# A change to a kernel

A Trainium2 kernel in Tile for eight cores. Each change is traced through the code before it is run; then its result is given, and at the end why.

## The inputs

From the reference program:

~~~python
D_MODEL = 1024
BATCH = 1
SEQ = 512
DEPTH = 2
HEAD_DIM = 64
N_HEADS_A = D_MODEL // HEAD_DIM // 2
N_GROUPS_B = D_MODEL // HEAD_DIM // 2
WIDTH_A = N_HEADS_A * HEAD_DIM
WIDTH_B = N_GROUPS_B * HEAD_DIM
MIX_WIDTH = WIDTH_A + WIDTH_B
MIX_IN_WIDTH = 3 * WIDTH_A + 2 * WIDTH_B
DILATED_PATTERNS = ((128, 1), (512, 4), (2048, 16))
SGU_CHUNK = 128
RWKV_HEADS = D_MODEL // HEAD_DIM
D_DECAY_LORA = 64
D_AAA_LORA = 64
D_MV_LORA = 32
D_GATE_LORA = 160
RWKV_GN_EPS = 64e-5
N_EXPERTS = 16
N_EXPERT_GROUPS = 4
EXPERTS_PER_GROUP = N_EXPERTS // N_EXPERT_GROUPS
TOP_K = 2
D_EXPERT = 256
N_EVEN = (DEPTH + 1) // 2
N_ODD = DEPTH // 2
RMS_EPS = 1e-6
kernel_name = 'hybrid_dilated_sgu_rwkv7_grouped_moe'
~~~

The reference program's inputs, by name, type and shape, before any split over the cores:

~~~text
x: bfloat16 [1, 512, 1024]
c: bfloat16 [1, 1024]
ada_w: bfloat16 [2, 2, 1024, 3072]
ada_b: bfloat16 [2, 2, 3072]
mix_w_in: bfloat16 [1, 1024, 2560]
mix_w_out: bfloat16 [1, 1024, 1024]
sgu_norm_g: bfloat16 [1, 512]
sgu_w: bfloat16 [1, 8, 128, 128]
sgu_b: bfloat16 [1, 8, 128]
rwkv_mu: bfloat16 [1, 6, 1024]
rwkv_w_rkv: bfloat16 [1, 3, 1024, 1024]
rwkv_w_o: bfloat16 [1, 1024, 1024]
rwkv_w0: bfloat16 [1, 1024]
rwkv_w1: bfloat16 [1, 1024, 64]
rwkv_w2: bfloat16 [1, 64, 1024]
rwkv_a0: bfloat16 [1, 1024]
rwkv_a1: bfloat16 [1, 1024, 64]
rwkv_a2: bfloat16 [1, 64, 1024]
rwkv_v0: bfloat16 [0, 1024]
rwkv_v1: bfloat16 [0, 1024, 32]
rwkv_v2: bfloat16 [0, 32, 1024]
rwkv_g1: bfloat16 [1, 1024, 160]
rwkv_g2: bfloat16 [1, 160, 1024]
rwkv_k_k: bfloat16 [1, 1024]
rwkv_k_a: bfloat16 [1, 1024]
rwkv_r_k: bfloat16 [1, 16, 64]
rwkv_ln_w: bfloat16 [1, 1024]
rwkv_ln_b: bfloat16 [1, 1024]
router_w: bfloat16 [1024, 16]
router_b: bfloat16 [16]
moe_w1: bfloat16 [2, 16, 1024, 256]
moe_w3: bfloat16 [2, 16, 1024, 256]
moe_w2: bfloat16 [2, 16, 256, 1024]
final_norm_g: bfloat16 [1024]
~~~

## The kernel

This version passes the check below. Parts that the changes do not touch are left out, as marked.

~~~python
import contextlib
from concourse import mybir
import concourse.bass as bass
BF = mybir.dt.bfloat16
F16 = mybir.dt.float16
F32 = mybir.dt.float32
I32 = mybir.dt.int32
ACT = mybir.ActivationFunctionType
ALU = mybir.AluOpType
AX = mybir.AxisListType
GROUPS = [list(range(8))]
ALL = ("core_a", "core_b", "hbm")
def input_shard_spec():
    return {
        "ada_w": (None, None, None, ALL),
        "ada_b": (None, None, ALL),
        "sgu_norm_g": (None, ALL),
        "sgu_w": (None, ALL, None, None),
        "sgu_b": (None, ALL, None),
        "rwkv_w_rkv": (None, None, None, ALL),
        "rwkv_w0": (None, ALL),
        "rwkv_w2": (None, None, ALL),
# ... lines 23 to 34 left out
def kernel(tc, ins, outs):
    nc = tc.nc
    out = outs[0]
    pids = {"v": nc.vector.partition_id(), "s": nc.sync.partition_id()}
    order = tc.manual_schedule()
    with order, tc.sbuf_pool(name="sb", bufs=1) as sb, tc.psum_pool(name="ps", bufs=7) as pp, tc.psum_pool(name="pw", bufs=1) as pw:
        Kernel(tc, nc, ins, out, sb, pp, pw, pids).run()
class Kernel:
    def __init__(self, tc, nc, ins, out, sb, pp, pw, pid):
        self.tc, self.nc, self.ins, self.out, self.sb, self.pp, self.pid = tc, nc, ins, out, sb, pp, pid
        self.cur = sb
        self.pw = pw
        self.mod = {}
        self.moew = {}
        self.adaw = {}
    def T(self, name, shape, dt=F16, tag=None):
        return self.cur.tile(shape, dt, name=name, tag=tag or name)
    def TP(self, name, shape, dt=F16, tag=None):
        return self.sb.tile(shape, dt, name=name, tag=tag or name)
    @contextlib.contextmanager
    def scope(self, name):
        with self.tc.sbuf_pool(name=name, bufs=1, reuse_waits="tile") as pool:
            self.cur = pool
            yield
        self.cur = self.sb
    def PS(self, name, shape, dt=F32):
        return self.pp.tile(shape, dt, name=name, tag="ps")
    def coll(self, dst, src, **kw):
        tc = self.tc
        with tc.collective(replica_groups=GROUPS, shared_outs=[dst], sems=1) as cc:
            n = cc.remote_dma_broadcast_einops(dst, src, remote_sem=cc.sems[0], **kw)
            cc.wait_inc(cc.sems[0], n, acquire=[dst])
    def load(self, dst, src, after=None):
        d = self.nc.sync.dma_start(out=dst, in_=src)
        if after is not None:
            info = mybir.DependencyInfo(mybir.DependencyClass.Sync, mybir.DependencyReason.DATA)
            self.tc.add_manual_dep(d.ins, after.ins.name, info, reason="prefetch behind an exchange")
        return d
    def warm(self, n, on=None, width=512):
        w = self.pw.tile([128, 512], F32, name="warm", tag="warm")
        for i in range(n):
            src = self.zero16[:, :width]
            if on is not None and i == 0:
                src = on
            self.nc.tensor.matmul(w[:, : src.shape[-1]], self.id16[:], src, start=True, stop=True)
    def consts0(self):
        nc, T = self.nc, self.T
# ... lines 82 to 84 left out
        D = T("dist", [128, 128], F32)
# ... lines 86 to 92 left out
        self.eps = self.TP("eps", [128, 4], F32)
# ... lines 94 to 99 left out
        self.zero16 = self.TP("zero16", [128, 512], F16)
        g.memset(self.zero16[:], 0.0)
        self.id16 = self.TP("id16", [128, 128], F16)
# ... lines 103 to 106 left out
    def consts(self):
        nc, T = self.nc, self.T
# ... lines 109 to 125 left out
        CS = T("CS", [128, 4, 128], F16)
# ... lines 127 to 136 left out
        T, D, le, g = self.T, self.D, self.le, self.nc.gpsimd
# ... lines 138 to 148 left out
        self.bdb16 = self.TP("bdb16", [128, 128], BF)
# ... lines 150 to 161 left out
        self.SUP = self.TP("SUP", [128, 64], F32)
        self.idp = self.TP("idp", [128, 64], F16)
# ... lines 164 to 169 left out
    def attention_bias(self):
        T, v, CS = self.T, self.nc.vector, self.CS
        self.BT = T("BT", [128, 512], F16)
        self.BS = T("BS", [128, 512], F16)
        v.tensor_scalar(self.BT[:], self.CT[:].rearrange("p a b -> p (a b)"), 0.0, -30000.0, ALU.is_equal, ALU.mult)
        v.tensor_scalar(self.BS[:], CS[:].rearrange("p a b -> p (a b)"), 0.0, -30000.0, ALU.is_equal, ALU.mult)
    def load_ada(self, l, s, after=None):
        t = self.TP("adaw%d%d" % (l, s), [128, 8, 384], BF, tag="adaw%d" % s)
        self.load(t[:], self.ins["ada_w"][l, s].rearrange("(p k) n -> p k n", k=8), after)
        self.adaw[l, s] = t
    def load_moe13(self, l, e, after=None):
        ins = self.ins
        if e == 0:
            self.moew[l] = [self.TP("w%d_%d" % (i, l), sh, BF, tag="mw%d" % i) for i, sh in ((1, [128, 2, 8, 256]), (3, [128, 2, 8, 256]), (2, [128, 2, 2, 1024]))]
        w1, w3, w2 = self.moew[l]
        self.load(w1[:, e], ins["moe_w1"][l, e].rearrange("(k p) n -> p k n", p=128), after)
        self.load(w3[:, e], ins["moe_w3"][l, e].rearrange("(k p) n -> p k n", p=128), after)
    def load_moe2(self, l, after=None):
        for e in range(2):
            self.load(self.moew[l][2][:, e], self.ins["moe_w2"][l, e].rearrange("(m p) c -> p m c", p=128), after)
    def loads0(self):
        T, ins, load = self.T, self.ins, self.load
        self.c_b = self.TP("c_b", [128, 8], BF)
        load(self.c_b[:], ins["c"][0].rearrange("(p k) -> p k", k=8))
        self.load_ada(0, 0)
        self.adab = T("adab", [12, 128], BF)
        load(self.adab[:], ins["ada_b"].rearrange("l s (j p) -> (l s j) p", p=128))
        self.xt = T("xt", [128, 4, 1024], BF)
        for b in range(4):
            load(self.xt[:, b, :], ins["x"][0, b * 128 : (b + 1) * 128, :])
    def load_win(self, after):
        self.win = self.T("win", [128, 8, 5, 64], BF)
        for i, seg in enumerate((0, 3, 1, 2, 4)):
            self.load(self.win[:, :, i, :], self.ins["mix_w_in"][0, :, bass.ds(self.pid["s"] * 64 + 512 * seg, 64)].rearrange("(k p) c -> p k c", p=128), after)
    def loads01(self, after):
        T, ins = self.T, self.ins
        def load(d, s_):
            self.load(d, s_, after)
# ... lines 208 to 224 left out
    def loads02(self, after):
        ins = self.ins
        def load(d, s_):
            self.load(d, s_, after)
        self.load_moe13(0, 1, after)
        vec = self.vec
        load(vec[0:48, :], ins["rwkv_mu"][0].rearrange("i (k p) -> (i k) p", p=128))
        load(vec[48:56, :], ins["final_norm_g"].rearrange("(k p) -> k p", p=128))
        for i, n in enumerate(["rwkv_w0", "rwkv_a0", "rwkv_k_k", "rwkv_k_a", "rwkv_ln_w", "rwkv_ln_b"]):
            load(vec[68 + i : 69 + i, :], ins[n][0:1])
        load(vec[74:75, :], ins["rwkv_r_k"].rearrange("a h n -> a (h n)"))
    def load_wout(self, i, after):
        wo = self.ins["mix_w_out"][0, 512 * i : 512 * i + 512].rearrange("(r p) c -> p r c", p=64)
        self.load(self.wout[64 * i : 64 * i + 64], wo, after)
    def load_wrkv(self, i, after):
        if i == 0:
            self.wrkv = self.TP("wrkv", [128, 3, 8, 128], BF)
        self.load(self.wrkv[:, i], self.ins["rwkv_w_rkv"][0, i].rearrange("(k p) n -> p k n", p=128), after)
    def loads_lora(self, after):
        ins, load = self.ins, self.load
# ... lines 245 to 255 left out
    def load_wo(self, after):
        self.wo = self.TP("wo", [128, 8, 1024], BF, tag="wproj")
        self.load(self.wo[:], self.ins["rwkv_w_o"][0].rearrange("(k p) c -> p k c", p=128), after)
    def ada_cols(self, sets, name, extra=0):
        nc, T = self.nc, self.T
        n = len(sets)
        ps = self.PS("ps_ada" + name, [128, 3 * n])
        for i, ls in enumerate(sets):
            for j in range(3):
                for k in range(8):
                    nc.tensor.matmul(ps[:, 3 * i + j : 3 * i + j + 1], self.adaw[ls][:, k, j * 128 : (j + 1) * 128],
                                     self.ca[:, k : k + 1], start=k == 0, stop=k == 7)
        mine = self.TP("ada_m" + name, [128, 3 * n + extra], F32)
        i0 = 2 * sets[0][0] + sets[0][1]
        self.ada_mine = nc.vector.tensor_tensor(mine[:, 0 : 3 * n], ps[:], self.adabT[:, 3 * i0 : 3 * (i0 + n)], ALU.add)
        return mine
    def ada_gather(self, mine, name):
        n = mine.shape[-1]
        every = self.TP("ada_e" + name, [128, 8, n], F32)
        self.coll(every[:], mine[:], repeat="R p f -> S p R f")
        return every
    def ada_part(self, sets, name):
        return self.ada_gather(self.ada_cols(sets, name), name)
    def ada_take(self, sets, every):
        nc = self.nc
        for i, ls in enumerate(sets):
            m = self.TP("mod%d%d" % ls, [128, 24], F32)
            nc.vector.tensor_copy(m[:].rearrange("p (r j) -> p r j", j=3), every[:, :, 3 * i : 3 * i + 3])
            nc.vector.tensor_scalar(m[:, 8:16], m[:, 8:16], 1.0, None, ALU.add)
            self.mod[ls] = m
    def squares(self, cs, ts, ps_ms, first, last):
        nc = self.nc
        nc.scalar.activation(self.sq[:, cs, ts], self.X[:, cs, ts], ACT.Square)
        for k in range(cs.start, cs.stop):
            nc.tensor.matmul(ps_ms, self.avg_b[:], self.sq[:, k, ts], start=first and k == cs.start, stop=last and k == cs.stop - 1)
    def rsqrt(self, out, in_, eps, scale=1.0, tmp=None):
        a = self.nc.scalar
        tmp = out if tmp is None else tmp
        a.activation(tmp, in_, ACT.Ln, bias=eps, scale=scale)
        a.activation(out, tmp, ACT.Exp, scale=-0.5)
    def table(self):
        self.nc.scalar.preload_act_table_set("natural_log_exp_and_others")
    def sigmoid(self, out, in_, tmp):
        nc = self.nc
        nc.scalar.activation(tmp, in_, ACT.Exp, scale=-1.0)
        nc.vector.tensor_scalar(tmp, tmp, 1.0, None, ALU.add)
        nc.vector.reciprocal(out, tmp)
    def shift16(self, ls):
        s = self.TP("shift%d%d" % ls, [128, 8], F16)
        self.nc.vector.tensor_copy(s[:], self.mod[ls][:, 0:8])
        return s
    def mixer0(self):
        nc, T, PS = self.nc, self.T, self.PS
        pe, v, a, g = nc.tensor, nc.vector, nc.scalar, nc.gpsimd
        W = self.win
        h0 = self.h0
        ps_qu = PS("ps_qu", [128, 512])
        ps_k = PS("ps_k", [64, 512])
# ... lines 314 to 318 left out
        def vz(t):
            for k in range(8):
                pe.matmul(ps_vz[:, t], h0[:, k, t * 128 : (t + 1) * 128], W[:, k, 3:5, :], start=k == 0, stop=k == 7)
# ... lines 322 to 362 left out
        P = []
# ... lines 364 to 412 left out
        sh = self.sh0 = self.shift16((0, 1))
        self.router_scale((0, 1))
        self.router_shift((0, 1))
        self.bias = [self.biases(sh, 0, 0)]
        self.warm(2)
        self.project(o_all, self.wout, (0, 0), (0, 1), sh, lambda i: None, 0)
    def router_scale(self, nxt):
        self.rws = self.TP("rws", [128, 8, 16], F32)
        self.nc.vector.tensor_tensor(self.rws[:], self.rw32[:], self.mod[nxt][:, 8:16].unsqueeze(2).to_broadcast([128, 8, 16]), ALU.mult)
    def router_shift(self, nxt):
        pe, v = self.nc.tensor, self.nc.vector
        m = self.mod[nxt]
        ps = self.PS("ps_rc", [64, 16])
        for k in range(8):
            pe.matmul(ps[:], m[:, k : k + 1].to_broadcast([128, 64]), self.rw32[:, k, :], start=k == 0, stop=k == 7)
        self.rc = self.TP("rt_c", [64, 16], F32)
        v.tensor_copy(self.rc[:], ps[:])
        return self.rc
    def project(self, o_all, w, ls, nxt, sh, then, l):
        nc, T, PS = self.nc, self.T, self.PS
        pe, v, a, g = nc.tensor, nc.vector, nc.scalar, nc.gpsimd
        m = self.mod[ls]
        scale = self.mod[nxt][:, 8:16]
        self.sq = self.TP("sq", [128, 8, 64], BF)
# ... lines 437 to 469 left out
        H = self.TP("Hm", [128, 8, 8, 64], F16)
# ... lines 471 to 489 left out
        if l == 0:
# ... lines 491 to 493 left out
            v.tensor_scalar(self.oneka[:], self.vecT[:, 71:72], -1.0, 1.0, ALU.mult, ALU.add)
    def biases(self, sh, l, e):
        pe, v = self.nc.tensor, self.nc.vector
        w1, w3, _ = self.moew[l]
        ps = self.PS("ps_bias", [128, 4])
        for j in range(2):
            for i, w in enumerate((w1, w3)):
                for k in range(8):
                    pe.matmul(ps[:, 2 * j + i : 2 * j + i + 1], w[:, e, k, j * 128 : (j + 1) * 128], sh[:, k : k + 1], start=k == 0, stop=k == 7)
        b = self.TP("bias%d" % e, [128, 4], F32)
        v.tensor_copy(b[:], ps[:])
        return b
    def route(self, s, s2):
        nc, T, PS = self.nc, self.T, self.PS
        pe, v, a, g = nc.tensor, nc.vector, nc.scalar, nc.gpsimd
        a.activation(s2, s2, ACT.Tanh, scale=0.5)
# ... lines 510 to 512 left out
        hi = T("rt_hi", [64, 4, 2], F32)
        lo = T("rt_lo", [64, 4, 2], F32)
# ... lines 515 to 536 left out
    def moe(self, l, sh):
        nc, T, PS = self.nc, self.T, self.PS
        pe, v, a, g = nc.tensor, nc.vector, nc.scalar, nc.gpsimd
        H = self.H
        w1, w3, w2 = self.moew[l]
        hid = []
        G = T("Gm", [128, 2, 8, 64], F16)
        def gates():
            gb = T("rt_gb", [128, 16, 64], F16)
            for i in range(2):
                ps = PS("ps_g", [128, 8, 64])
                for e in range(8):
                    pe.matmul(ps[:, e, :], self.gt[:, 8 * i + e : 8 * i + e + 1].to_broadcast([64, 128]), self.id16[0:64, 0:64], start=True, stop=True)
                a.activation(gb[:, 8 * i : 8 * i + 8, :], ps[:], ACT.Copy)
            self.coll(G[:], gb[:], rearrange="R p (S e) t -> S p e R t")
# ... lines 552 to 598 left out
            def mm(c, i):
                pe.matmul(pss[c][:], w2[:, i // 2, i % 2, c * 128 : (c + 1) * 128], hid[i][:, :, ts], start=i == 0, stop=i == 3)
# ... lines 601 to 621 left out
        def new(nm, part):
            return T(nm, [128, 8, 8, part[1] - part[0]], F16, tag="%s%d%d" % (nm, l, part[0]))
        def total(part):
            ts, n = slice(*part), part[1] - part[0]
            ps = PS("ps_sum", [128, 8, n])
            for r in range(8):
                pe.matmul(ps[:], self.id16[:], recvs[part][:, r], start=r == 0, stop=r == 7)
            v.tensor_tensor(self.X[:, :, ts], self.X[:, :, ts], ps[:], ALU.add)
        def scaled(part):
            ts, n = slice(*part), part[1] - part[0]
            if l == 0:
                xa = T("xb%d" % part[0], [128, 8, n], F16)
                o, x, dims = xa[:], self.X[:, :, ts], [128, 8, n]
                scale = self.mod[1, 0][:, 8:16].unsqueeze(2)
            else:
                xa = T("xb%d" % part[0], [128, 2, 4, n], F16)
                o, x = xa[:], self.X[:, :, ts].rearrange("p (a j) t -> p j a t", j=2)
                dims = [128, 2, 4, n]
                scale = self.vecT[:, 48:56].rearrange("p (a j) -> p j a", j=2).unsqueeze(3)
            v.tensor_tensor(o, x, scale.to_broadcast(dims), ALU.mult)
            return xa
# ... lines 643 to 645 left out
    def middle(self, parts, sends, recvs, w2_part, total, scaled, evs):
        T, PS = self.T, self.PS
        pe, v, a = self.nc.tensor, self.nc.vector, self.nc.scalar
        A, B, C = self.parts = parts
        xas, pms = {}, {}
# ... lines 651 to 653 left out
        def squares(p):
            ts = slice(*p)
            a.activation(self.sq[:, :, ts], self.X[:, :, ts], ACT.Square)
        def mean(p):
            pms[p] = PS("ps_ms", [128, p[1] - p[0]])
            for k in range(8):
                pe.matmul(pms[p][:], self.avg_b[:], self.sq[:, k, slice(*p)], start=k == 0, stop=k == 7)
        def norm(p):
            n = p[1] - p[0]
            rs = T("rb", [128, n], F16, tag="rb0%d" % p[0])
            rf = T("rbf", [128, n], F32, tag="rbf%d" % p[0])
            self.rsqrt(rs[:], pms[p][:], self.eps[:, 0:1], tmp=rf[:])
            v.tensor_tensor(self.h1[:, :, slice(*p)], xas[p][:], rs[:].unsqueeze(1).to_broadcast([128, 8, n]), ALU.mult)
        w2_part(A, sends[A], range(4))
        outs = [recvs[p][:] for p in parts] + [self.Hh[p] for p in parts]
        with self.tc.collective(replica_groups=GROUPS, shared_outs=outs, sems=6) as cc:
            def exchange(p):
                sem, dst = cc.sems[parts.index(p)], recvs[p][:]
                n = cc.remote_dma_broadcast_einops(dst, sends[p][:], remote_sem=sem, rearrange="R p S c t -> S p R c t")
                cc.wait_inc(sem, n, acquire=[dst])
            def gather(p):
                sem, dst = cc.sems[3 + parts.index(p)], self.Hh[p]
                n = cc.remote_dma_broadcast_einops(dst, self.h1[:, :, slice(*p)], remote_sem=sem, repeat="R p k t -> S p k R t")
                cc.wait_inc(sem, n, acquire=[dst])
            exchange(A)
            self.ada_take([(1, 0)], evs[0])
            self.sh1 = self.shift16((1, 0))
            w2_part(B, sends[B], range(4))
            exchange(B)
# ... lines 683 to 688 left out
            total(B)
            squares(B)
            xas[B] = scaled(B)
            mean(A)
            norm(A)
            gather(A)
            mean(B)
            total(C)
            squares(C)
            xas[C] = scaled(C)
            norm(B)
            gather(B)
            mean(C)
            self.shifted(B[0], 64)
            norm(C)
            gather(C)
            self.mixer1_start()
    def shifted(self, lo, hi):
        v, sh = self.nc.vector, self.sh1
        if hi == 64:
            self.hfull = self.TP("hfull", [128, 8, 64])
            self.hs = self.TP("hs", [128, 8, 64])
        h, hs = self.hfull, self.hs
        v.tensor_tensor(h[:, :, lo:hi], self.h1[:, :, lo:hi], sh[:].unsqueeze(2).to_broadcast([128, 8, hi - lo]), ALU.add)
        e = min(hi + 1, 64)
        v.tensor_tensor(hs[:, :, lo + 1 : e], h[:, :, lo : e - 1], h[:, :, lo + 1 : e], ALU.subtract)
    def tail(self, parts, sends, recvs, w2_part, total, scaled, evs):
        nc, T, PS = self.nc, self.T, self.PS
        pe, v, a = nc.tensor, nc.vector, nc.scalar
        size = {p: p[1] - p[0] for p in parts}
        falls = {p: T("fall%d" % p[0], [4 * size[p], 8, 256], BF) for p in parts}
# ... lines 720 to 722 left out
        for n, o in own.items():
            v.tensor_reduce(o[:], self.id16[0 : 4 * n, 0 : 4 * n].rearrange("p (a t) -> p t a", t=n), AX.X, ALU.add)
        def squares(p):
            ts = slice(*p)
            a.activation(self.sq[:, :, ts], self.X[:, :, ts], ACT.Square)
        psf, pms, rss = {}, {}, {}
        def turn(p):
            n, ts = size[p], slice(*p)
            psf[p] = PS("ps_fin", [4 * n, 2, 128], F16)
            for j in range(2):
                pe.transpose(psf[p][:, j, :], xas[p][:, j], self.id16[:])
            pms[p] = PS("ps_ms", [4 * n, n])
            for k in range(8):
                pe.matmul(pms[p][:], self.avg_b[:, 0 : 4 * n], self.sq[:, k, ts], start=k == 0, stop=k == 7)
        def pick(p):
            n = size[p]
            rss[p] = T("rb", [4 * n, 1], F32, tag="rb%d" % p[0])
            junk = T("rj", [4 * n, n], F32, tag="rj%d" % p[0])
            v.scalar_tensor_tensor(junk[:], pms[p][:], 1.0, own[n][:], ALU.mult, ALU.mult, accum_out=rss[p][:])
            self.rsqrt(rss[p][:], rss[p][:], self.eps[0 : 4 * n, 0:1])
        def final(p):
            fo = T("fo", [4 * size[p], 2, 128], BF, tag="fo%d" % p[0])
            v.tensor_scalar(fo[:], psf[p][:], rss[p][:], None, ALU.mult)
            return fo
        outs = [recvs[p][:] for p in parts] + [falls[p][:] for p in parts]
        with self.tc.collective(replica_groups=GROUPS, shared_outs=outs, sems=6) as cc:
            def exchange(p):
                sem, dst = cc.sems[parts.index(p)], recvs[p][:]
                n = cc.remote_dma_broadcast_einops(dst, sends[p][:], remote_sem=sem, rearrange="R p S c t -> S p R c t")
                cc.wait_inc(sem, n, acquire=[dst])
            def gather(p, fo):
                sem, dst = cc.sems[3 + parts.index(p)], falls[p][:]
                n = cc.remote_dma_broadcast_einops(dst, fo[:].rearrange("p j c -> p (j c)"), remote_sem=sem, repeat="R p f -> S p R f")
                cc.wait_inc(sem, n, acquire=[dst])
                n = size[p]
                for q in range(4):
                    (nc.sync, nc.scalar)[q % 2 if p == parts[2] else 0].dma_start(out=out[q, p[0] : p[1]], in_=falls[p][n * q : n * q + n])
            A, B, C = parts
# ... lines 761 to 785 left out
    def rwkv_weights(self, q):
        v = self.nc.vector
        mu = self.vecT[:, 0:48]
        if q == 0:
# ... lines 790 to 794 left out
        for k in range(8):
            for dst, m in zip(pr, (self.nmu, mu)):
                v.tensor_scalar(dst[:, k], self.wrkv[:, q, k], m[:, 8 * i + k : 8 * i + k + 1], None, ALU.mult)
        self.W.append(pr)
    def lora_weights(self):
        self.lorm = self.TP("lorm", [128, 8, 288])
        for i, lo, hi in ((1, 0, 64), (4, 64, 128), (5, 128, 288)):
            mu = self.vecT[:, 8 * i : 8 * i + 8].unsqueeze(2).to_broadcast([128, 8, hi - lo])
            self.nc.gpsimd.tensor_tensor(self.lorm[:, :, lo:hi], self.lora1[:, :, lo:hi], mu, ALU.mult)
    def mixer1_start(self):
        PS, pe, v, sh = self.PS, self.nc.tensor, self.nc.vector, self.sh1
        ps_b = PS("ps_b3", [128, 4])
        for q in range(3):
            for k in range(8):
                pe.matmul(ps_b[:, q : q + 1], self.wrkv[:, q, k, :], sh[:, k : k + 1], start=k == 0, stop=k == 7)
        self.b3 = b3 = self.TP("b3", [128, 4], F32)
        v.tensor_copy(b3[:, 0:3], ps_b[:, 0:3])
        v.tensor_tensor(b3[:, 3:4], b3[:, 1:2], self.vecT[:, 70:71], ALU.mult)
        self.p3 = [PS(n, [128, 8, 64]) for n in ("ps_r1", "ps_k1")] + [self.pw.tile([128, 8, 64], F32, name="ps_v1", tag="warm")]
        for p in self.p3:
            pe.matmul(p[:].rearrange("p r t -> p (r t)"), self.id16[:], self.zero16[:], start=True, stop=False, skip_group_check=True)
    def mixer1(self):
        nc, T, PS, vec = self.nc, self.T, self.PS, self.vecT
        pe, v, a, g = nc.tensor, nc.vector, nc.scalar, nc.gpsimd
        W0, A0, KK, KA, LW, LB, RK = (vec[:, 68 + i : 69 + i] for i in range(7))
        Hs, m10, b3 = self.Hs, self.mod[1, 0], self.b3
        parts, Hh = self.parts, self.Hh
        A, B, C = parts
        pr_, pk, pv = self.p3
        Wr, Wk, Wv = self.W
        before = Hs[A][:, :, A[1] - A[0] - 1 : 8 * (A[1] - A[0]) : A[1] - A[0]]
        v.tensor_scalar(before[:, :, 0:1], self.sh1[:].unsqueeze(2), -1.0, None, ALU.mult)
        def proj(p, W, part, mid=None, which=(0, 1)):
            lo, hi = part
            if 0 in which:
                for k in range(8):
                    pe.matmul(p[:, :, lo:hi], W[0][:, k], Hh[part][:, k], start=False, stop=False, skip_group_check=True)
            if 1 not in which:
                return
            if mid:
                mid()
            e = min(hi + 1, 64)
            for k in range(8):
                pe.matmul(p[:, :, lo + 1 : e], W[1][:, k], Hh[part][:, k, :, 0 : e - lo - 1], start=False, stop=part == C and k == 7, skip_group_check=True)
            if part == A:
                for k in range(8):
                    pe.matmul(p[:, :, 0:1], W[1][:, k], before[:, k].unsqueeze(2), start=False, stop=False, skip_group_check=True)
        h, hs = self.hfull, self.hs
        hpm = T("hprevm", [128, 8, 8], F32)
        hp = T("hprev", [128, 8], F32)
        v.tensor_tensor(hpm[:], before, self.mine8[:].unsqueeze(1).to_broadcast([128, 8, 8]), ALU.mult)
        v.tensor_reduce(hp[:], hpm[:], AX.X, ALU.add)
        v.tensor_tensor(hp[:], hp[:], m10[:, 0:8], ALU.add)
        self.shifted(*C)
        v.tensor_tensor(hs[:, :, 0:1], hp[:].unsqueeze(2), h[:, :, 0:1], ALU.subtract)
        proj(pk, Wk, A, which=(0,))
        ps = PS("ps_l", [128, 3, 64])
        groups = [(0, 64, 0), (64, 128, 64), (128, 256, 0), (256, 288, 0)]
        pe.matmul(ps[:].rearrange("p i t -> p (i t)"), self.id16[:], self.zero16[:, 0:192], start=True, stop=False, skip_group_check=True)
        for L, x_ in ((self.lora1, h), (self.lorm, hs)):
            for i, (lo, hi, p0) in enumerate(groups):
                for k in range(8):
                    pe.matmul(ps[p0 : p0 + hi - lo, max(0, i - 1), :], L[:, k, lo:hi], x_[:, k, :], start=False, stop=k == 7 and x_ is hs, skip_group_check=True)
        hid = T("lhid", [128, 3, 64])
        g.memset(hid[:, 2, :], 0.0)
# ... lines 860 to 864 left out
        a.activation(hid[0:32, 2, :], ps[0:32, 2, :], ACT.Sigmoid)
        v.tensor_copy(hid[64:128, 0, :], ps[64:128, 0, :])
        hid_all = T("lhid_all", [128, 8, 3, 64])
        self.coll(hid_all[:], hid[:], repeat="R p i t -> S p R i t")
        proj(pk, Wk, A, which=(1,))
        proj(pk, Wk, B)
        proj(pk, Wk, C)
        ps_k = pk[:].rearrange("p r t -> p (r t)")
        ps_w = PS("ps_w", [128, 512])
        i0 = pe.matmul(ps_w[:], self.wa2[0:64], hid_all[0:64, :, 0, :], start=True, stop=True)
        self.load_ada(1, 1, i0)
        self.load_moe13(1, 0, i0)
        ps_a = PS("ps_a", [128, 512])
        pe.matmul(ps_a[:], self.wa2[64:128], hid_all[64:128, :, 0, :], start=True, stop=True)
        kk = T("kk", [128, 512])
        a.activation(kk[:], ps_k, ACT.Identity, scale=KK, bias=b3[:, 3:4])
        sq = T("kk2", [128, 512], BF)
        v.tensor_tensor(sq[:], kk[:], kk[:], ALU.mult)
        ps_n = PS("ps_n", [128, 512])
        proj(pr_, Wr, A, lambda: pe.matmul(ps_n[:], self.bdb16[:], sq[:], start=True, stop=True))
        sw = T("sw", [128, 512], F32)
        a.activation(sw[:], ps_w[:], ACT.Sigmoid, bias=W0)
        at = T("at", [128, 512])
        a.activation(at[:], ps_a[:], ACT.Sigmoid, bias=A0)
        self.table()
        proj(pr_, Wr, B)
        proj(pr_, Wr, C)
        proj(pv, Wv, A)
        proj(pv, Wv, B, which=(0,))
        c = T("cum", [128, 512], F32)
        v.tensor_tensor_scan(c[:], self.reset[:].rearrange("p a b -> p (a b)"), sw[:], 0.0, ALU.mult, ALU.add)
        c3 = c[:].rearrange("p (a b) -> p a b", b=64)
        rn = T("rn", [128, 512], F32)
        a.activation(rn[:], ps_n[:], ACT.Ln, bias=self.eps[:, 3:4], scale=float(2.0**20))
        a.activation(rn[:], rn[:], ACT.Exp, bias=self.eps[:, 2:3], scale=-0.5)
        chat = T("chat", [128, 8, 64], F32)
        g.tensor_tensor(chat[:], c3[:, :, 63:64].to_broadcast([128, 8, 64]), c3, ALU.subtract)
        KD = 0.6065306597126334
        E2 = T("E2", [128, 512], BF)
        E4 = T("E4", [128, 512])
        a.activation(E1[:, :, 2:66], c3, ACT.Exp, scale=-KD)
        a.activation(E2[:], c[:], ACT.Exp, scale=KD)
        k2 = T("k2", [128, 512])
        v.tensor_scalar(k2[:], at[:], KA, self.oneka[:], ALU.mult, ALU.add)
        v.scalar_tensor_tensor(kk[:], rn[:], 1e12, kk[:], ALU.min, ALU.mult)
        AR = T("AR", [128, 4, 2, 128])
        Eb = E1[:].rearrange("p (a c) t -> p a c t", c=2)
        split = "p (a c t) -> p a c t"
        Bt = T("Bt", [128, 512], BF)
        bb = T("bb", [128, 512])
        v.tensor_tensor(bb[:], kk[:], at[:], ALU.mult)
        v.tensor_tensor(AR[:, :, 0].rearrange("p a (c t) -> p a c t", c=2), kk[:].rearrange(split, c=2, t=64), Eb[:, :, :, 1:65], ALU.mult)
        v.tensor_tensor(Bt[:], bb[:], E2[:], ALU.mult)
        a.activation(E4[:], chat[:].rearrange("p a b -> p (a b)"), ACT.Exp, scale=-KD)
        rT = T("rT", [128, 512])
        a.activation(rT[:], pr_[:].rearrange("p r t -> p (r t)"), ACT.Identity, bias=b3[:, 0:1])
        Dc = T("Dc", [128, 8], F32)
        a.activation(Dc[:], c3[:, :, 63], ACT.Exp, scale=-KD)
        Kt = T("Kt", [128, 512], BF)
        Bh = T("Bh", [128, 512])
        Kh = T("Kh", [128, 512])
        vT = T("vT", [128, 512])
        def tokmajor(nm, src):
            p = PS("ps_t" + nm, [128, 4, 128], F16)
            for t in range(4):
                pe.transpose(p[:, t, :], AR[:, t, 0, :] if src is None else src[:, t * 128 : (t + 1) * 128], self.id16[:])
            return p
        Btok, Ktok, Vtok = (T(x + "tok", [128, 4, 128]) for x in "BKV")
        U0, W0t = (T(x, [128, 4, 2, 64]) for x in ("U0", "W0"))
        CP = [slice(64 * cc, 64 * cc + 64) for cc in range(2)]
        PT, PR, MR = ([T("P%s%d" % (n, h_), [128, 4, 128]) for h_ in range(2)] for n in ("T", "R", "M"))
        MA = [T("MA%d" % h_, [128, 4, 64]) for h_ in range(2)]
        Pm = [T("Pm%d" % h_, [128, 4, 128], tag="Pm%da" % h_) for h_ in range(2)]
        Sn = [T("S0", [128, 4, 64], tag="Sn%d0" % h_) for h_ in range(2)]
        def pair(dst, L, i, h_):
            hp = CP[h_]
            p = PS("ps_pair", [128, 4, 128])
            for tb in range(4):
                pe.matmul(p[:, tb], L[hp, tb * 128 : (tb + 1) * 128], AR[hp, tb, i], start=True, stop=True)
            v.tensor_tensor(dst[h_][:], p[:], self.SUI[:, i, :].unsqueeze(1).to_broadcast([128, 4, 128]), ALU.mult)
        def pair_a(h_):
            hp = CP[h_]
            p = PS("ps_pa", [128, 4, 64])
            for tb in range(4):
                for cc in range(2):
                    t0 = tb * 128 + cc * 64
                    pe.matmul(p[CP[cc], tb], Kt[hp, t0 : t0 + 64], AR[hp, tb, 0, CP[cc]], start=True, stop=True)
            v.tensor_tensor(MA[h_][:], p[:], self.SUP[:].unsqueeze(1).to_broadcast([128, 4, 64]), ALU.mult)
        def normal(h_):
            p = PS("ps_L", [128, 4, 128], F16)
            for tb in range(4):
                pe.transpose(p[:, tb, :], PT[h_][:, tb, :], self.id16[:])
            a.activation(Pm[h_][:], p[:], ACT.Copy)
        def start_sum(h_):
            for cc in range(2):
                g.tensor_tensor(Sn[h_][CP[cc]], PT[h_][CP[cc], :, CP[cc]], self.idp[CP[cc]].unsqueeze(1).to_broadcast([64, 4, 64]), ALU.add)
        def square(h_, lev):
            pm, pt = Pm[h_], PT[h_]
            npt = npm = None
            p3 = PS("ps_pm", [128, 4, 128])
            for tb in range(4):
                pe.matmul(p3[:, tb, :], pt[:, tb, :], pm[:, tb, :], start=True, stop=True)
            npm = T("Pmn", [128, 4, 128], tag="Pmn%d%d" % (h_, lev % 3))
            if h_:
                v.tensor_copy(npm[:], p3[:])
            else:
                a.activation(npm[:], p3[:], ACT.Copy)
            if lev < 4:
                p2 = PS("ps_pt", [128, 4, 128])
                for tb in range(4):
                    pe.matmul(p2[:, tb, :], pm[:, tb, :], pt[:, tb, :], start=True, stop=True)
                npt = T("PTn", [128, 4, 128], tag="PTn%d%d" % (h_, lev % 3))
                a.activation(npt[:], p2[:], ACT.Copy)
            Pm[h_], PT[h_] = npm, npt
        def grow(h_, lev):
            p = PS("ps_S", [128, 4, 64])
            for tb in range(4):
                pe.matmul(p[:, tb, :], Pm[h_][:, tb, :], Sn[h_][:, tb, :], start=True, stop=True)
            n = T("Sn", [128, 4, 64], tag="Sn%d%d" % (h_, lev % 2))
            v.tensor_tensor(n[:], p[:], Sn[h_][:], ALU.add)
            Sn[h_] = n
        def wstart():
            p = PS("ps_mv", [128, 4, 2, 64])
            for h_ in range(2):
                for tb in range(4):
                    for cp in CP:
                        pe.matmul(p[cp, tb, h_, :], MA[h_][cp, tb, :], Vtok[cp, tb, CP[h_]], start=True, stop=True)
            a.activation(W0t[:], p[:], ACT.Copy)
        pair(PT, Bt, 0, 0)
        pair(PT, Bt, 0, 1)
        v.scalar_tensor_tensor(k2[:], ps_k, b3[:, 1:2], k2[:], ALU.add, ALU.mult)
        v.tensor_tensor(Kt[:], k2[:], E2[:], ALU.mult)
        proj(pv, Wv, B, which=(1,))
        mine = self.ada_cols([(1, 1)], "d")
        i0 = self.ada_mine
        self.load_wo(i0)
        self.load_moe13(1, 1, i0)
        self.load_moe2(1, i0)
        normal(0)
# ... lines 1004 to 1007 left out
        GT = [T("GT%d" % cc, [128, 4, 128]) for cc in range(2)]
        g.memset(GT[0][:], 0.0)
        g.tensor_tensor(Bh[:], bb[:], E4[:], ALU.mult)
        g.tensor_tensor(Kh[:], k2[:], E4[:], ALU.mult)
        square(0, 0)
        square(1, 0)
        v.tensor_tensor(AR[:, :, 1].rearrange("p a (c t) -> p a c t", c=2), rT[:].rearrange(split, c=2, t=64), Eb[:, :, :, 2:66], ALU.mult)
        pair_a(0)
        pair_a(1)
        pr = T("pr", [128, 512])
        g.tensor_tensor(pr[:], rT[:], k2[:], ALU.mult)
        g.tensor_scalar(pr[:], pr[:], RK, None, ALU.mult)
        extra = {}
        for lev in range(1, 6):
            for h_ in range(2):
                grow(h_, lev)
                if lev < 5:
                    square(h_, lev)
            if lev in (1, 2):
                pair(PR, Bt, 1, lev - 1)
            if lev in (3, 4):
                pair(MR, Kt, 1, lev - 3)
            if lev == 1:
                self.ada_take([(1, 1)], ev)
                sh = self.shift16((1, 1))
                self.router_scale((1, 1))
                proj(pv, Wv, C)
                a.activation(vT[:], pv[:].rearrange("p r t -> p (r t)"), ACT.Identity, bias=b3[:, 2:3])
                a.activation(U0[:].rearrange("p t h n -> p t (h n)"), tokmajor("A", None)[:], ACT.Copy, scale=-1.0)
            if lev == 2:
                p = PS("ps_tV", [128, 4, 128])
                for tb in range(4):
                    pe.matmul(p[:, tb, :], vT[:, tb * 128 : (tb + 1) * 128], self.cen16[:], start=True, stop=True)
                a.activation(Vtok[:], p[:], ACT.Copy)
            if lev == 3:
                wstart()
                ps_g = PS("ps_g1", [128, 512])
                pe.matmul(ps_g[:], self.g2[:, 0], hid_all[:, :, 1, :], start=True, stop=False)
                pe.matmul(ps_g[:], self.g2[0:32, 1], hid_all[0:32, :, 2, :], start=False, stop=True)
                ps_b = PS("ps_b", [128, 512])
                pe.matmul(ps_b[:], self.bd16[:], pr[:], start=True, stop=True)
# ... lines 1049 to 1053 left out
                a.activation(Btok[:], tokmajor("B", Bh)[:], ACT.Copy)
            if lev == 4:
                a.activation(Ktok[:], tokmajor("K", Kh)[:], ACT.Copy)
        yt = []
        for q in range(2):
            ps_y = PS("ps_yw", [128, 2, 128])
            yt.append(ps_y)
            pe.matmul(ps_y[:].rearrange("p a b -> p (a b)"), self.id16[:], self.zero16[:, 0:256], start=True, stop=False, skip_group_check=True)
        for tb in range(4):
            for h_ in range(2):
                pe.matmul(yt[tb // 2][CP[h_], tb % 2], Vtok[:, tb, CP[h_]], MR[h_][:, tb, :], start=False, stop=False, skip_group_check=True)
        W = T("Wf", [128, 4, 2, 64])
        U2 = [T("Uf%d" % q, [128, 2, 2, 64]) for q in range(2)]
        def solve(p, src, tb, i):
            for h_ in range(2):
                for cp in CP:
                    pe.matmul(p[cp, i, h_, :], Sn[h_][cp, tb, :], src[cp, tb, h_, :], start=True, stop=True)
        for q in range(2):
# ... lines 1072 to 1076 left out
        for tb in range(4):
# ... lines 1078 to 1081 left out
        def trans(cc, q):
            p = PS("ps_gt", [128, 2, 128])
            for t in range(2):
                pe.matmul(p[:, t], U2[q][CP[cc], t].rearrange("p h n -> p (h n)"), Btok[CP[cc], 2 * q + t, :], start=True, stop=True)
            ts = slice(2 * q, 2 * q + 2)
            if cc:
                v.tensor_tensor(GT[1][:, ts], p[:], bdb, ALU.mult)
            else:
                for hp in CP:
                    a.activation(GT[0][hp, ts, hp], p[hp, :, hp], ACT.Copy)
        def inject(cc):
            p = PS("ps_hc", [128, 4, 64])
            cp = CP[cc]
            for h_ in range(2):
                hp = CP[h_]
                for tb in range(4):
                    pe.matmul(p[hp, tb, :], Btok[cp, tb, hp], W[cp, tb, h_, :], start=True, stop=False)
                    pe.matmul(p[hp, tb, :], Ktok[cp, tb, hp], Vtok[cp, tb, hp], start=False, stop=True)
            a.activation(Hc[cc][:], p[:], ACT.Copy)
# ... lines 1101 to 1109 left out
        for h_ in range(2):
            for tb in range(4):
                pe.matmul(ps_q[CP[h_], tb, :], U2[tb // 2][:, tb % 2, h_, :], PR[h_][:, tb, :], start=True, stop=True)
        Q = T("Q", [128, 4, 128])
# ... lines 1114 to 1116 left out
        def inner(tb):
            q, t = tb // 2, tb % 2
            for h_ in range(2):
                hp = CP[h_]
                pe.matmul(yt[q][hp, t], W[:, tb, h_, :], PR[h_][:, tb, :], start=False, stop=False, skip_group_check=True)
        def squares(lo, hi):
            y = yt[lo // 256][:].rearrange("p a b -> p (a b)")[:, lo % 256 : lo % 256 + hi - lo]
            y2 = T("y2", [128, hi - lo], BF, tag="y2%d" % lo)
            a.activation(y2[:], y, ACT.Square)
            return lo, hi, y, y2
        def variance(lo, hi, y, y2):
            ps_v2 = PS("ps_var", [128, hi - lo])
            pe.matmul(ps_v2[:], self.bda16[:], y2[:], start=True, stop=True)
            rf = T("rv", [128, hi - lo], F32, tag="rv%d" % lo)
            rv = T("rv16", [128, hi - lo], tag="rv16%d" % lo)
            self.rsqrt(rv[:], ps_v2[:], self.eps[:, 1:2], tmp=rf[:])
            return y, rv
        def finish(lo, hi, y, rv):
            cs = slice(lo, hi)
            yn = T("yn", [128, hi - lo], tag="yn%d" % lo)
            v.scalar_tensor_tensor(yn[:], y, LW, rv[:], ALU.mult, ALU.mult)
            v.tensor_tensor(yn[:], yn[:], bv[:, cs], ALU.add)
            v.tensor_tensor(o2[:, cs], yn[:], gT[:, cs], ALU.mult)
        st = {1: Hc[0][:, 0, :]}
        def outer(ch):
            tb, cc = ch // 2, ch % 2
            for hp in CP:
                pe.matmul(yt[ch // 4][hp, tb % 2, CP[cc]], st[ch][hp], Q[hp, tb, CP[cc]], start=False, stop=ch % 4 == 3 and hp is CP[1], skip_group_check=True)
# ... lines 1145 to 1179 left out
        self.bias = [self.biases(sh, 1, 0)]
# ... lines 1181 to 1186 left out
        nc, T, PS = self.nc, self.T, self.PS
# ... lines 1188 to 1232 left out
    def run(self):
        with self.scope("s0"):
            self.first()
        with self.scope("s1"):
            self.moe(0, self.sh0)
        with self.scope("s2"):
            sh = self.mixer1()
        with self.scope("s3"):
            self.moe(1, sh)
~~~

## The check

Each version is built for the chip and then run in the instruction-level simulator with its race detector on. The run must end, and the outputs must be finite and agree with the reference within bounds. A version can fail by a data race, a semaphore race, a deadlock, NaN or inf, wrong values, a read of memory that it has not written, or a refusal by the build. The simulator fills memory that was never written with NaN and refuses most reads of bytes that still belong to an earlier tile. Tile gives a tile its slot at its first write; tiles of one tag take their slots in the order in which the code first writes them, while other ready work may be reordered; a deadlock over slots is found when the kernel is built.

## Change 1, to the kernel above

~~~diff
--- before.py
+++ after.py
@@ -692,19 +692,22 @@
             mean(A)
             norm(A)
             gather(A)
+            self.mixer1_bias()
             mean(B)
             total(C)
+            self.mixer1_start()
             squares(C)
             xas[C] = scaled(C)
             norm(B)
             gather(B)
             mean(C)
-            self.shifted(B[0], 64)
+            for p in self.p3:
+                pe.matmul(p[:].rearrange("p r t -> p (r t)"), self.id16[:], self.zero16[:], start=False, stop=False, skip_group_check=True)
+            self.shifted(self.nc.gpsimd, B[0], 64)
             norm(C)
             gather(C)
-            self.mixer1_start()
-    def shifted(self, lo, hi):
-        v, sh = self.nc.vector, self.sh1
+    def shifted(self, v, lo, hi):
+        sh = self.sh1
         if hi == 64:
             self.hfull = self.TP("hfull", [128, 8, 64])
             self.hs = self.TP("hs", [128, 8, 64])
@@ -801,7 +804,7 @@
         for i, lo, hi in ((1, 0, 64), (4, 64, 128), (5, 128, 288)):
             mu = self.vecT[:, 8 * i : 8 * i + 8].unsqueeze(2).to_broadcast([128, 8, hi - lo])
             self.nc.gpsimd.tensor_tensor(self.lorm[:, :, lo:hi], self.lora1[:, :, lo:hi], mu, ALU.mult)
-    def mixer1_start(self):
+    def mixer1_bias(self):
         PS, pe, v, sh = self.PS, self.nc.tensor, self.nc.vector, self.sh1
         ps_b = PS("ps_b3", [128, 4])
         for q in range(3):
@@ -810,6 +813,8 @@
         self.b3 = b3 = self.TP("b3", [128, 4], F32)
         v.tensor_copy(b3[:, 0:3], ps_b[:, 0:3])
         v.tensor_tensor(b3[:, 3:4], b3[:, 1:2], self.vecT[:, 70:71], ALU.mult)
+    def mixer1_start(self):
+        PS, pe = self.PS, self.nc.tensor
         self.p3 = [PS(n, [128, 8, 64]) for n in ("ps_r1", "ps_k1")] + [self.pw.tile([128, 8, 64], F32, name="ps_v1", tag="warm")]
         for p in self.p3:
             pe.matmul(p[:].rearrange("p r t -> p (r t)"), self.id16[:], self.zero16[:], start=True, stop=False, skip_group_check=True)
@@ -840,12 +845,12 @@
                 for k in range(8):
                     pe.matmul(p[:, :, 0:1], W[1][:, k], before[:, k].unsqueeze(2), start=False, stop=False, skip_group_check=True)
         h, hs = self.hfull, self.hs
+        self.shifted(v, *C)
         hpm = T("hprevm", [128, 8, 8], F32)
         hp = T("hprev", [128, 8], F32)
         v.tensor_tensor(hpm[:], before, self.mine8[:].unsqueeze(1).to_broadcast([128, 8, 8]), ALU.mult)
         v.tensor_reduce(hp[:], hpm[:], AX.X, ALU.add)
         v.tensor_tensor(hp[:], hp[:], m10[:, 0:8], ALU.add)
-        self.shifted(*C)
         v.tensor_tensor(hs[:, :, 0:1], hp[:].unsqueeze(2), h[:, :, 0:1], ALU.subtract)
         proj(pk, Wk, A, which=(0,))
         ps = PS("ps_l", [128, 3, 64])
@@ -868,7 +873,7 @@
         self.coll(hid_all[:], hid[:], repeat="R p i t -> S p R i t")
         proj(pk, Wk, A, which=(1,))
         proj(pk, Wk, B)
-        proj(pk, Wk, C)
+        proj(pk, Wk, C, which=(0,))
         ps_k = pk[:].rearrange("p r t -> p (r t)")
         ps_w = PS("ps_w", [128, 512])
         i0 = pe.matmul(ps_w[:], self.wa2[0:64], hid_all[0:64, :, 0, :], start=True, stop=True)
@@ -876,27 +881,24 @@
         self.load_moe13(1, 0, i0)
         ps_a = PS("ps_a", [128, 512])
         pe.matmul(ps_a[:], self.wa2[64:128], hid_all[64:128, :, 0, :], start=True, stop=True)
-        kk = T("kk", [128, 512])
-        a.activation(kk[:], ps_k, ACT.Identity, scale=KK, bias=b3[:, 3:4])
-        sq = T("kk2", [128, 512], BF)
-        v.tensor_tensor(sq[:], kk[:], kk[:], ALU.mult)
-        ps_n = PS("ps_n", [128, 512])
-        proj(pr_, Wr, A, lambda: pe.matmul(ps_n[:], self.bdb16[:], sq[:], start=True, stop=True))
+        proj(pk, Wk, C, which=(1,))
         sw = T("sw", [128, 512], F32)
         a.activation(sw[:], ps_w[:], ACT.Sigmoid, bias=W0)
         at = T("at", [128, 512])
         a.activation(at[:], ps_a[:], ACT.Sigmoid, bias=A0)
         self.table()
-        proj(pr_, Wr, B)
-        proj(pr_, Wr, C)
-        proj(pv, Wv, A)
-        proj(pv, Wv, B, which=(0,))
         c = T("cum", [128, 512], F32)
         v.tensor_tensor_scan(c[:], self.reset[:].rearrange("p a b -> p (a b)"), sw[:], 0.0, ALU.mult, ALU.add)
         c3 = c[:].rearrange("p (a b) -> p a b", b=64)
-        rn = T("rn", [128, 512], F32)
-        a.activation(rn[:], ps_n[:], ACT.Ln, bias=self.eps[:, 3:4], scale=float(2.0**20))
-        a.activation(rn[:], rn[:], ACT.Exp, bias=self.eps[:, 2:3], scale=-0.5)
+        kk = T("kk", [128, 512])
+        v.tensor_scalar(kk[:], ps_k, KK, b3[:, 3:4], ALU.mult, ALU.add)
+        sq = T("kk2", [128, 512], BF)
+        v.tensor_tensor(sq[:], kk[:], kk[:], ALU.mult)
+        ps_n = PS("ps_n", [128, 512])
+        proj(pr_, Wr, A)
+        proj(pr_, Wr, B, lambda: pe.matmul(ps_n[:], self.bdb16[:], sq[:], start=True, stop=True))
+        proj(pr_, Wr, C)
+        proj(pv, Wv, A)
         chat = T("chat", [128, 8, 64], F32)
         g.tensor_tensor(chat[:], c3[:, :, 63:64].to_broadcast([128, 8, 64]), c3, ALU.subtract)
         KD = 0.6065306597126334
@@ -904,6 +906,9 @@
         E4 = T("E4", [128, 512])
         a.activation(E1[:, :, 2:66], c3, ACT.Exp, scale=-KD)
         a.activation(E2[:], c[:], ACT.Exp, scale=KD)
+        rn = T("rn", [128, 512], F32)
+        a.activation(rn[:], ps_n[:], ACT.Ln, bias=self.eps[:, 3:4], scale=float(2.0**20))
+        a.activation(rn[:], rn[:], ACT.Exp, bias=self.eps[:, 2:3], scale=-0.5)
         k2 = T("k2", [128, 512])
         v.tensor_scalar(k2[:], at[:], KA, self.oneka[:], ALU.mult, ALU.add)
         v.scalar_tensor_tensor(kk[:], rn[:], 1e12, kk[:], ALU.min, ALU.mult)
@@ -932,9 +937,8 @@
         Btok, Ktok, Vtok = (T(x + "tok", [128, 4, 128]) for x in "BKV")
         U0, W0t = (T(x, [128, 4, 2, 64]) for x in ("U0", "W0"))
         CP = [slice(64 * cc, 64 * cc + 64) for cc in range(2)]
-        PT, PR, MR = ([T("P%s%d" % (n, h_), [128, 4, 128]) for h_ in range(2)] for n in ("T", "R", "M"))
-        MA = [T("MA%d" % h_, [128, 4, 64]) for h_ in range(2)]
-        Pm = [T("Pm%d" % h_, [128, 4, 128], tag="Pm%da" % h_) for h_ in range(2)]
+        PR, MR = ([T("P%s%d" % (n, h_), [128, 4, 128]) for h_ in range(2)] for n in ("R", "M"))
+        MA, PT, Pm = ([T("%s%d" % (n, h_), [128, 4, 64]) for h_ in range(2)] for n in ("MA", "PT", "Pm"))
         Sn = [T("S0", [128, 4, 64], tag="Sn%d0" % h_) for h_ in range(2)]
         def pair(dst, L, i, h_):
             hp = CP[h_]
@@ -942,44 +946,45 @@
             for tb in range(4):
                 pe.matmul(p[:, tb], L[hp, tb * 128 : (tb + 1) * 128], AR[hp, tb, i], start=True, stop=True)
             v.tensor_tensor(dst[h_][:], p[:], self.SUI[:, i, :].unsqueeze(1).to_broadcast([128, 4, 128]), ALU.mult)
-        def pair_a(h_):
+        def pair_a(dst, L, h_, mask):
             hp = CP[h_]
             p = PS("ps_pa", [128, 4, 64])
             for tb in range(4):
                 for cc in range(2):
                     t0 = tb * 128 + cc * 64
-                    pe.matmul(p[CP[cc], tb], Kt[hp, t0 : t0 + 64], AR[hp, tb, 0, CP[cc]], start=True, stop=True)
-            v.tensor_tensor(MA[h_][:], p[:], self.SUP[:].unsqueeze(1).to_broadcast([128, 4, 64]), ALU.mult)
+                    pe.matmul(p[CP[cc], tb], L[hp, t0 : t0 + 64], AR[hp, tb, 0, CP[cc]], start=True, stop=True)
+            v.tensor_tensor(dst[h_][:], p[:], mask.unsqueeze(1).to_broadcast([128, 4, 64]), ALU.mult)
         def normal(h_):
-            p = PS("ps_L", [128, 4, 128], F16)
+            p = PS("ps_L", [128, 4, 64], F16)
             for tb in range(4):
-                pe.transpose(p[:, tb, :], PT[h_][:, tb, :], self.id16[:])
+                for cp in CP:
+                    pe.transpose(p[cp, tb, :], PT[h_][cp, tb, :], self.id16[cp, cp])
             a.activation(Pm[h_][:], p[:], ACT.Copy)
+        def product(p, x, y):
+            for tb in range(4):
+                for cp in CP:
+                    pe.matmul(p[cp, tb, :], x[cp, tb, :], y[cp, tb, :], start=True, stop=True)
         def start_sum(h_):
-            for cc in range(2):
-                g.tensor_tensor(Sn[h_][CP[cc]], PT[h_][CP[cc], :, CP[cc]], self.idp[CP[cc]].unsqueeze(1).to_broadcast([64, 4, 64]), ALU.add)
+            g.tensor_tensor(Sn[h_][:], PT[h_][:], self.idp[:].unsqueeze(1).to_broadcast([128, 4, 64]), ALU.add)
         def square(h_, lev):
             pm, pt = Pm[h_], PT[h_]
             npt = npm = None
-            p3 = PS("ps_pm", [128, 4, 128])
-            for tb in range(4):
-                pe.matmul(p3[:, tb, :], pt[:, tb, :], pm[:, tb, :], start=True, stop=True)
-            npm = T("Pmn", [128, 4, 128], tag="Pmn%d%d" % (h_, lev % 3))
+            p3 = PS("ps_pm", [128, 4, 64])
+            product(p3, pt, pm)
+            npm = T("Pmn", [128, 4, 64], tag="Pmn%d%d" % (h_, lev % 3))
             if h_:
                 v.tensor_copy(npm[:], p3[:])
             else:
                 a.activation(npm[:], p3[:], ACT.Copy)
             if lev < 4:
-                p2 = PS("ps_pt", [128, 4, 128])
-                for tb in range(4):
-                    pe.matmul(p2[:, tb, :], pm[:, tb, :], pt[:, tb, :], start=True, stop=True)
-                npt = T("PTn", [128, 4, 128], tag="PTn%d%d" % (h_, lev % 3))
+                p2 = PS("ps_pt", [128, 4, 64])
+                product(p2, pm, pt)
+                npt = T("PTn", [128, 4, 64], tag="PTn%d%d" % (h_, lev % 3))
                 a.activation(npt[:], p2[:], ACT.Copy)
             Pm[h_], PT[h_] = npm, npt
         def grow(h_, lev):
             p = PS("ps_S", [128, 4, 64])
-            for tb in range(4):
-                pe.matmul(p[:, tb, :], Pm[h_][:, tb, :], Sn[h_][:, tb, :], start=True, stop=True)
+            product(p, Pm[h_], Sn[h_])
             n = T("Sn", [128, 4, 64], tag="Sn%d%d" % (h_, lev % 2))
             v.tensor_tensor(n[:], p[:], Sn[h_][:], ALU.add)
             Sn[h_] = n
@@ -990,11 +995,11 @@
                     for cp in CP:
                         pe.matmul(p[cp, tb, h_, :], MA[h_][cp, tb, :], Vtok[cp, tb, CP[h_]], start=True, stop=True)
             a.activation(W0t[:], p[:], ACT.Copy)
-        pair(PT, Bt, 0, 0)
-        pair(PT, Bt, 0, 1)
+        pair_a(PT, Bt, 0, self.SUP[:])
+        pair_a(PT, Bt, 1, self.SUP[:])
         v.scalar_tensor_tensor(k2[:], ps_k, b3[:, 1:2], k2[:], ALU.add, ALU.mult)
         v.tensor_tensor(Kt[:], k2[:], E2[:], ALU.mult)
-        proj(pv, Wv, B, which=(1,))
+        proj(pv, Wv, B)
         mine = self.ada_cols([(1, 1)], "d")
         i0 = self.ada_mine
         self.load_wo(i0)
@@ -1012,8 +1017,8 @@
         square(0, 0)
         square(1, 0)
         v.tensor_tensor(AR[:, :, 1].rearrange("p a (c t) -> p a c t", c=2), rT[:].rearrange(split, c=2, t=64), Eb[:, :, :, 2:66], ALU.mult)
-        pair_a(0)
-        pair_a(1)
+        pair_a(MA, Kt, 0, self.SUP[:])
+        pair_a(MA, Kt, 1, self.SUP[:])
         pr = T("pr", [128, 512])
         g.tensor_tensor(pr[:], rT[:], k2[:], ALU.mult)
         g.tensor_scalar(pr[:], pr[:], RK, None, ALU.mult)
~~~

### Trace

1. The diff, in order.
 - `middle`: `mixer1_bias()` goes after `gather(A)` (tag "ps", `b3`). `mixer1_start()` goes after `total(C)` (two "ps" slots and the "warm" slot). Three zero matmuls are added into `p3`. `shifted` takes an engine, here `nc.gpsimd`.
 - `mixer1_start` is split in two.
 - `mixer1`: `shifted(v, *C)` moves up. `proj(pk, Wk, C)` is split around `ps_w`/`ps_a`. `kk` becomes a Vector op. The `ps_n` matmul moves into `proj(pr_, Wr, B)`. `rn` moves after `E2`. `proj(pv, Wv, B)` is made whole and later.
 - `PT`, `Pm`, `Pmn`, `PTn` shrink from [128,4,128] to [128,4,64]. `pair_a` gains destination, operand and mask. `normal`, `start_sum`, `square` and `grow` work on 64-wide blocks.

2. Do the earlier bias matmuls read unwritten data? They read `self.wrkv` and `self.sh1`; `self.sh1 = self.shift16((1, 0))` stands right after `exchange(A)`, earlier. `vecT` was already read in `project` for `l == 0` (`self.vecT[:, 71:72]`). The lines that build `vecT` and issue the wrkv loads are partly left out, but no printed statement between the new place and the old one writes either. Outside `mixer1_bias`, `b3` is first read in `mixer1`. Closed.

3. Does `p3`, held earlier, starve "ps"? At `mean(B)` the live tiles are `ps_b3` (soon copied) and `pms[B]`. `total(C)` adds `ps_sum`; then `ps_r1` and `ps_k1`; then `pms[C]`. That is at most six of 7 even if `ps_b3` lingers, and `pms[A]` was consumed by `norm(A)`. No wait here needs a later reader.

4. Could slots rotate strictly, so that `ps_k1`'s slot is demanded too soon? From `ps_r1` the sequence is r1, k1, ms, l, w, a, n, then two `ps_pa`. Under rotation the second `ps_pa` would want k1's slot, while its mask multiply precedes the `k2` read of `ps_k` on Vector: a cycle. The code refutes rotation: `yt` holds two `ps_yw` tiles until `squares` and `finish`, while `trans`, `inject` and `ps_q` take many more tiles. Slots come from those that are free. At the two `ps_pa` only `ps_k1` is certainly still held, with `pr_` freed by the `rT` read and `ps_n` by `rn`. No deadlock.

5. Is "warm" asked for while `ps_v1` holds it? Between the new and old places of `mixer1_start` come `squares(C)`, `scaled(C)`, `norm(B)`, `gather(B)`, `mean(C)`, `shifted`, `norm(C)`, `gather(C)`. As printed, none calls `warm`.

6. Do the added matmuls alter `p3`? They compute id16.T @ zero16, which is 0, with `start=False` over all 512 columns. The earlier `start=True` matmul wrote the whole bank and set its bits, so 0 + 0 remains. `pe` is unpacked at the head of `middle`. Each tile has its own bank, so no other `start=True` clears these bits.

7. Is `shifted` legal on GpSimd? It reads `h1` and `sh` (F16, SBUF) and writes `hfull` and `hs` in SBUF. The Trainium skill's PSUM page bars GpSimd only from PSUM, and no operand lies there. The second op reads `h` from the same partitions as the first, so each Q7 core reads its own bytes. Later Vector code reading `h` column C[1] is an ordinary tile dependency. With C starting at 0, as `hs[:, :, 0:1]` implies, C writes hs columns 1..C[1] and the GpSimd call B[0]+1..63; B[0] equals C[1], so all are covered once.
 If the exchange waits sit on GpSimd's queue, `shifted` follows `gather(B)`'s and needs nothing later than `norm(B)`; `gather(C)` needs `norm(C)`, independent of it. No cycle.

8. Moving `shifted(v, *C)` before `hpm`: its inputs are `h1` and `sh1`, both older, and `hs[:, :, 0:1]` still comes after both `h` and `hp`.

9. Is `pk` complete before `kk` reads it? A: which 0, then 1; B: both; C: which 0, then `proj(pk, Wk, C, which=(1,))`, whose k == 7 sets stop. `kk` is written after that. `tensor_scalar(kk, ps_k, KK, b3[:, 3:4], mult, add)` gives KK·pk + KK·b, the same as the activation, since `b3[:, 3:4]` is `b3[:, 1:2]` times column 70. It has one PSUM tensor input, and pointer scalars do not count. Two pointer scalars must share a dtype: `b3` is F32; `vecT`'s creation is left out, though the removed activation used the same pair as scale and bias. Nothing printed shows a clash.

10. `ps_n`: `sq` is written before `proj(pr_, Wr, A)`; `mid` runs inside B, since `which` holds 1; the `rn` Ln comes after. `rn` precedes the `kk` min/mult. `pr_` ends with C before `rT`. `pv`: A, then B whole, then C at lev 1, then the `vT` read. Every slice is accumulated once.

11. Is the packed `PT` the right matrix? For cc=1, tb=2: lhsT is `L[hp, 320:384]`, rhs `AR[hp, 2, 0, 64:128]`, output `p[64:128, 2]`: exactly the old diagonal block. The old `start_sum` took only diagonal blocks while `grow` contracted over all 128, so off-diagonal blocks had to be zero under the mask.
 Does `SUP` carry the same sign as `SUI[:, 0]`? Both masks' builders are left out. `U0` is copied with `scale=-1.0` while `W0t` is copied plainly from `MA`·V, and `U2` and `W` both multiply `Btok` positively. Hence `MA`'s mask already holds the minus of the removal term. The sum I + PT, grown by squares, needs the same minus. `SUP` is therefore the consistent strict mask; values agree.

12. `normal`: cp=64:128 transposes `PT[64:128, tb, :]` with `id16[64:128, 64:128]`, both on partitions 64..127, into `p[64:128, tb, :]`, F16 like the input. Sixty-four unit-step elements from byte 128·tb are aligned pairs, as the Trainium skill's PSUM page asks of 2-byte transposes. All of `p` is written before the Copy.

13. `product`: row tile 0 writes partitions 0..63, row tile 64 writes 64..127, in one bank. Is that a collision? The Trainium skill measured the error for different row tiles in one bank × quadrant; here quadrants 0-1 and 2-3 are separate, though AWS's wording there speaks of the bank. `solve` and `wstart` issue the same form, and the checked version ran them. Every matmul is `start=True, stop=True` with nothing accumulating, so cleared bits cannot matter.

14. Levels: `square(h, 0)` writes tags `Pmn h0`, `PTn h0`; lev 1 slot 1, lev 2 slot 2, lev 3 slot 0, where lev 0's tiles were last read by `grow` and `square` at lev 1. At lev 4 `npt` is None and is not read, since lev 5 only grows. `Sn` alternates 0, 1, 0, 1, 0, 1, each old tile read by the previous `grow`. `start_sum` matches `idp` [128,64]. Its call, and that of `normal(1)`, stand in left-out lines. Tags "Pm0" and "PM0" differ in case, so they do not merge.

15. Weighing: no fault was found. The riskiest new access is `product`'s two row tiles in one bank, closed by `p[cp, tb, :]` keeping them in different quadrants; next is the mask `SUP` for `PT`, closed by the sign argument on `U0` and `W0t`. The forecast is a pass, with small doubt over left-out lines.

Verdict before the run: it passes the check (chance of passing: 85 in 100).

### Result

The version passed the check.

## Why change 1 passed

A near version deadlocked:

~~~text
concourse.bass_interp.DeadlockException: Deadlock detected!
Tile warm_1358 (needed by I-1359, InstMatmult from kernel.py::79) is waiting for a slot of tag 'warm' (without tag= or offset=, a tile's tag is its name) of pool 'pw' (bufs=1); all of that tag's slots are held by ps_v1_1335.
If the tiles on a line above must be live at the same time, raise bufs= for their tag or give some of them another tag.
Core 0, ins I-1360, InstMatmult from kernel.py::79 deadlocked waiting for instruction I-1359, InstMatmult from kernel.py::79 to start in instruction I-1360
[cut]
~~~

From that version to this one:

~~~diff
--- before.py
+++ after.py
@@ -702,5 +702,6 @@
             gather(B)
             mean(C)
-            self.warm(3)
+            for p in self.p3:
+                pe.matmul(p[:].rearrange("p r t -> p (r t)"), self.id16[:], self.zero16[:], start=False, stop=False, skip_group_check=True)
             self.shifted(self.nc.gpsimd, B[0], 64)
             norm(C)
~~~

The easiest place to break was the early `mixer1_start()`. It takes the only slot of tag "warm" (pool `pw`, `bufs=1`) for `ps_v1`, right after `total(C)`. `ps_v1` is `pv` in `mixer1`, and its last printed read is the `vT` activation at lev 1, so the slot stays taken through the rest of `middle`.

The near version called `self.warm(3)` after `mean(C)`. `warm` asks `pw` for a new tile under the same tag. The message says so: `warm_1358` waits for tag 'warm', "all of that tag's slots are held by ps_v1_1335". `ps_v1` can be released only after work that the code writes behind the warm matmuls, `tc.manual_schedule()` makes TensorE issue its instructions in the order written, and the build reports the deadlock.

This version fills the same place on TensorE with `pe.matmul(p[:]..., self.id16[:], self.zero16[:], start=False, stop=False, skip_group_check=True)` over `self.p3`. It writes tiles that already hold their slots, so no slot is requested. It is harmless to the sums: the `start=True` matmul of `mixer1_start` set the bits of all 512 columns, so, by the Trainium skill's PSUM page, a matmul without `first_mm` adds, and what it adds is id16 times zeros.

The trace in hindsight. The forecast was right. Steps 5 and 6 decided it: step 5 asked who takes "warm" while `ps_v1` holds it, step 6 showed the added matmuls add 0. The weighing in step 15 named `product` as riskiest and left the "warm" slot out.

No step of the trace was found false.

Step 11 inferred `SUP`'s sign from the copies of `U0` and `W0t`, because the lines that build the masks are left out; the result settles that values agree. Steps 9 and 14 also lean on left-out lines. Step 13's bank doubt is settled in the simulator only; for the chip it rests on separate quadrants.

To carry over. When a long-lived PSUM tile is taken earlier from a one-slot tag, check every later request for that tag up to the tile's last read; filler matmuls there can write tiles that already hold slots, adding zeros without `start=True`, or take a tile of another tag that has a free slot.
